# Re-timing the modulation-weight stream, output-tile order, gain-row loads and weight splits around the first mixer and both feed-forward blocks

A Trainium2 kernel in raw Bass, reviewed for correctness before it was run.

## The reference

~~~python
import jax, jax.numpy as jnp
from jax import lax
import numpy as np
D_MODEL = 1024
BATCH = 1
SEQ = 256
DEPTH = 2
CHUNK = 128
A_GROUPS = 8
A_WIDTH = 1024
A_GROUP_DIM = A_WIDTH // A_GROUPS
POOL_WINDOWS = (2, 4, 8, 16)
B_GROUPS = len(POOL_WINDOWS)
B_GROUP_DIM = 128
B_WIDTH = B_GROUPS * B_GROUP_DIM
C_WIDTH = 512
CONV_WIDTH = 3
D_HEADS = 8
HEAD_DIM = 64
D_WIDTH = D_HEADS * HEAD_DIM
ROT_DIM = HEAD_DIM // 4
ROPE_THETA = 500000.0
MOBA_BLOCK = 256
MOBA_TOPK = 3
MOBA_Q_CHUNK = 64
D_FF = 2816
N_EVEN = (DEPTH + 1) // 2
N_ODD = DEPTH // 2
EPS = 1e-6
kernel_name = "hybrid_gmlp_pool_shortconv_moba_block"
def rms_norm(x, g):
    xf = x.astype(jnp.float32)
    y = xf * lax.rsqrt(jnp.mean(xf * xf, axis=-1, keepdims=True) + EPS)
    return (y * g.astype(jnp.float32)).astype(x.dtype)
def layer_norm(x, g, b):
    xf = x.astype(jnp.float32)
    mu = jnp.mean(xf, axis=-1, keepdims=True)
    var = jnp.mean(jnp.square(xf - mu), axis=-1, keepdims=True)
    y = (xf - mu) * lax.rsqrt(var + EPS)
    return (y * g.astype(jnp.float32) + b.astype(jnp.float32)).astype(x.dtype)
def causal_dwconv(x, w):
    k = w.shape[0]
    return lax.conv_general_dilated(
        x, w[:, None, :].astype(x.dtype), window_strides=(1,), padding=[(k - 1, 0)],
        dimension_numbers=('NWC', 'WIO', 'NWC'), feature_group_count=x.shape[-1])
def spatial_gating(u, v, v_g, v_b, w_s, b_s):
    bsz, s, _ = v.shape
    v = layer_norm(v, v_g, v_b)
    vc = v.reshape(bsz, s // CHUNK, CHUNK, A_GROUPS, A_GROUP_DIM)
    causal = jnp.tril(jnp.ones((CHUNK, CHUNK), dtype=bool))
    w = jnp.where(causal, w_s, jnp.zeros((), w_s.dtype))
    mixed = jnp.einsum('gij,bnjgd->bnigd', w, vc) + b_s.T[None, None, :, :, None]
    return u * mixed.reshape(bsz, s, A_WIDTH)
def multiscale_pool(xb, pool_w, pool_scale):
    bsz, s, _ = xb.shape
    xf = xb.astype(jnp.float32).reshape(bsz, s, B_GROUPS, B_GROUP_DIM)
    cs = jnp.cumsum(xf, axis=1)
    t = jnp.arange(s)
    outs = []
    for gi, w in enumerate(POOL_WINDOWS):
        csg = cs[:, :, gi]
        lag = jnp.pad(csg[:, :s - w], ((0, 0), (w, 0), (0, 0)))
        cnt = jnp.minimum(t + 1, w).astype(jnp.float32)[None, :, None]
        outs.append((csg - lag) / cnt - xf[:, :, gi])
    pooled = jnp.stack(outs, axis=2).astype(xb.dtype)
    mixed = jnp.einsum('bsgd,gde->bsge', pooled, pool_w).reshape(bsz, s, B_WIDTH)
    return mixed * pool_scale
def partial_rotary(x, pos):
    half = ROT_DIM // 2
    inv_freq = ROPE_THETA ** (-jnp.arange(0, ROT_DIM, 2, dtype=jnp.float32) / ROT_DIM)
    ang = pos.astype(jnp.float32)[:, None, :, None] * inv_freq
    cos, sin = jnp.cos(ang), jnp.sin(ang)
    xr = x[..., :ROT_DIM].astype(jnp.float32)
    x1, x2 = xr[..., :half], xr[..., half:]
    rot = jnp.concatenate([x1 * cos - x2 * sin, x2 * cos + x1 * sin], axis=-1)
    return jnp.concatenate([rot.astype(x.dtype), x[..., ROT_DIM:]], axis=-1)
def moba_attention(q, k, v):
    bsz, nh, s, dh = q.shape
    nb = -(-s // MOBA_BLOCK)
    pad = nb * MOBA_BLOCK - s
    kp = jnp.pad(k, ((0, 0), (0, 0), (0, pad), (0, 0)))
    vp = jnp.pad(v, ((0, 0), (0, 0), (0, pad), (0, 0)))
    k_blocks = kp.reshape(bsz, nh, nb, MOBA_BLOCK, dh)
    v_blocks = vp.reshape(bsz, nh, nb, MOBA_BLOCK, dh)
    k_mean = jnp.mean(k_blocks.astype(jnp.float32), axis=3)
    topk = min(MOBA_TOPK, nb)
    scale = dh ** -0.5
    bi = jnp.arange(bsz)[:, None, None, None]
    hi = jnp.arange(nh)[None, :, None, None]
    def chunk(start):
        cur = start // MOBA_BLOCK
        qf = lax.dynamic_slice_in_dim(q, start, MOBA_Q_CHUNK, axis=2).astype(jnp.float32)
        gate = jnp.einsum('bhqd,bhnd->bhqn', qf, k_mean)
        gate = jnp.where(jnp.arange(nb) < cur, gate, -jnp.inf)
        _, idx = lax.top_k(gate, topk)
        valid = jnp.arange(topk) < cur
        k_sel = k_blocks[bi, hi, idx].astype(jnp.float32)
        v_sel = v_blocks[bi, hi, idx].astype(jnp.float32)
        s_sel = jnp.einsum('bhqd,bhqnld->bhqnl', qf, k_sel) * scale
        s_sel = jnp.where(valid[:, None], s_sel, -jnp.inf)
        k_own = lax.dynamic_slice_in_dim(kp, cur * MOBA_BLOCK, MOBA_BLOCK, axis=2).astype(jnp.float32)
        v_own = lax.dynamic_slice_in_dim(vp, cur * MOBA_BLOCK, MOBA_BLOCK, axis=2).astype(jnp.float32)
        s_own = jnp.einsum('bhqd,bhld->bhql', qf, k_own) * scale
        q_pos = start + jnp.arange(MOBA_Q_CHUNK)
        k_pos = cur * MOBA_BLOCK + jnp.arange(MOBA_BLOCK)
        s_own = jnp.where(k_pos[None, :] <= q_pos[:, None], s_own, -jnp.inf)
        logits = jnp.concatenate(
            [s_sel.reshape(bsz, nh, MOBA_Q_CHUNK, topk * MOBA_BLOCK), s_own], axis=-1)
        p = jax.nn.softmax(logits, axis=-1)
        p_sel = p[..., :topk * MOBA_BLOCK].reshape(bsz, nh, MOBA_Q_CHUNK, topk, MOBA_BLOCK)
        p_own = p[..., topk * MOBA_BLOCK:]
        o = (jnp.einsum('bhqnl,bhqnld->bhqd', p_sel, v_sel)
             + jnp.einsum('bhql,bhld->bhqd', p_own, v_own))
        return o.astype(q.dtype)
    starts = jnp.arange(s // MOBA_Q_CHUNK) * MOBA_Q_CHUNK
    out = lax.map(chunk, starts)
    return out.transpose(1, 2, 0, 3, 4).reshape(bsz, nh, s, dh)
def mixer_ab(h, w_in, v_g, v_b, w_s, b_s, pool_w, pool_scale, w_out):
    proj = h @ w_in
    u, v, xb = jnp.split(proj, [A_WIDTH, 2 * A_WIDTH], axis=-1)
    ya = spatial_gating(jax.nn.gelu(u), jax.nn.gelu(v), v_g, v_b, w_s, b_s)
    yb = multiscale_pool(xb, pool_w, pool_scale)
    return jnp.concatenate([ya, yb], axis=-1) @ w_out
def mixer_cd(h, pos, w_in, conv_w, w_out):
    bsz, s, _ = h.shape
    proj = h @ w_in
    cb, cc, cx, q, k, v = jnp.split(
        proj, [C_WIDTH, 2 * C_WIDTH, 3 * C_WIDTH, 3 * C_WIDTH + D_WIDTH, 3 * C_WIDTH + 2 * D_WIDTH], axis=-1)
    yc = cb * causal_dwconv(cc * cx, conv_w)
    def heads(t):
        return t.reshape(bsz, s, D_HEADS, HEAD_DIM).transpose(0, 2, 1, 3)
    qh = partial_rotary(heads(q), pos)
    kh = partial_rotary(heads(k), pos)
    yd = moba_attention(qh, kh, heads(v)).transpose(0, 2, 1, 3).reshape(bsz, s, D_WIDTH)
    return jnp.concatenate([yc, yd], axis=-1) @ w_out
def conv_ffn(h, w_up, conv_w, w_down):
    up = causal_dwconv(h @ w_up, conv_w)
    g, u = jnp.split(up, 2, axis=-1)
    return (jax.nn.silu(g) * u) @ w_down
def setup_inputs(seed: int = 0) -> dict:
    key = jax.random.key(seed)
    ks = jax.random.split(key, 24)
    f32 = jnp.float32
    def dense(k, shape, fan_in):
        return jax.random.normal(k, shape, f32) * (fan_in ** -0.5)
    def gain(k, shape):
        return 1.0 + 0.1 * jax.random.normal(k, shape, f32)
    x = jax.random.normal(ks[0], (BATCH, SEQ, D_MODEL), f32)
    c = jax.random.normal(ks[1], (BATCH, D_MODEL), f32)
    offset = jax.random.randint(ks[2], (BATCH,), 0, 2048, dtype=jnp.int32)
    positions = offset[:, None] + jnp.arange(SEQ, dtype=jnp.int32)[None, :]
    return {
        'x': x,
        'c': c,
        'positions': positions,
        'ab_w_in': dense(ks[3], (N_EVEN, D_MODEL, 2 * A_WIDTH + B_WIDTH), D_MODEL),
        'ab_vnorm_g': gain(ks[4], (N_EVEN, A_WIDTH)),
        'ab_vnorm_b': 0.1 * jax.random.normal(ks[5], (N_EVEN, A_WIDTH), f32),
        'ab_spatial_w': dense(ks[6], (N_EVEN, A_GROUPS, CHUNK, CHUNK), CHUNK),
        'ab_spatial_b': gain(ks[7], (N_EVEN, A_GROUPS, CHUNK)),
        'ab_pool_w': dense(ks[8], (N_EVEN, B_GROUPS, B_GROUP_DIM, B_GROUP_DIM), B_GROUP_DIM),
        'ab_pool_scale': gain(ks[9], (N_EVEN, B_WIDTH)),
        'ab_w_out': dense(ks[10], (N_EVEN, A_WIDTH + B_WIDTH, D_MODEL), A_WIDTH + B_WIDTH),
        'cd_w_in': dense(ks[11], (N_ODD, D_MODEL, 3 * C_WIDTH + 3 * D_WIDTH), D_MODEL),
        'cd_conv_w': dense(ks[12], (N_ODD, CONV_WIDTH, C_WIDTH), CONV_WIDTH),
        'cd_w_out': dense(ks[13], (N_ODD, C_WIDTH + D_WIDTH, D_MODEL), C_WIDTH + D_WIDTH),
        'ffn_w_up': dense(ks[14], (DEPTH, D_MODEL, 2 * D_FF), D_MODEL),
        'ffn_conv_w': dense(ks[15], (DEPTH, CONV_WIDTH, 2 * D_FF), CONV_WIDTH),
        'ffn_w_down': dense(ks[16], (DEPTH, D_FF, D_MODEL), D_FF),
        'ada_w': 0.02 * jax.random.normal(ks[17], (DEPTH, D_MODEL, 6 * D_MODEL), f32),
        'ada_b': 0.02 * jax.random.normal(ks[18], (DEPTH, 6 * D_MODEL), f32),
        'norm_g': gain(ks[19], (DEPTH, 4, D_MODEL)),
    }
def reference(x, c, positions, ab_w_in, ab_vnorm_g, ab_vnorm_b, ab_spatial_w, ab_spatial_b,
              ab_pool_w, ab_pool_scale, ab_w_out, cd_w_in, cd_conv_w, cd_w_out,
              ffn_w_up, ffn_conv_w, ffn_w_down, ada_w, ada_b, norm_g):
    c_act = jax.nn.silu(c)
    for i in range(DEPTH):
        mod = (c_act @ ada_w[i] + ada_b[i])[:, None, :]
        sh1, sc1, gt1, sh2, sc2, gt2 = jnp.split(mod, 6, axis=-1)
        g = norm_g[i]
        h = rms_norm(x, g[0]) * (1.0 + sc1) + sh1
        j = i // 2
        if i % 2 == 0:
            y = mixer_ab(h, ab_w_in[j], ab_vnorm_g[j], ab_vnorm_b[j], ab_spatial_w[j],
                         ab_spatial_b[j], ab_pool_w[j], ab_pool_scale[j], ab_w_out[j])
        else:
            y = mixer_cd(h, positions, cd_w_in[j], cd_conv_w[j], cd_w_out[j])
        x = x + gt1 * rms_norm(y, g[1])
        h = rms_norm(x, g[2]) * (1.0 + sc2) + sh2
        y = conv_ffn(h, ffn_w_up[i], ffn_conv_w[i], ffn_w_down[i])
        x = x + gt2 * rms_norm(y, g[3])
    return x
_drawn_inputs = setup_inputs
def setup_inputs(seed=0):
    import zlib
    import numpy as np
    out = dict(_drawn_inputs(seed))
    spreads = {}
    factors = {}
    for name, (base, spread) in spreads.items():
        noise = np.random.default_rng([zlib.crc32(name.encode()), seed]).standard_normal(out[name].shape)
        drawn = base * np.exp(spread * noise) if base else spread * noise
        out[name] = __import__('jax').numpy.asarray(drawn.astype(out[name].dtype))
    for name, factor in factors.items():
        out[name] = (out[name] * factor).astype(out[name].dtype)
    return out
~~~

## The kernel before

This version passed the check below.

Parts that the change does not touch are left out, as marked.

~~~python
from contextlib import ExitStack
import numpy as np
import concourse.bass as bass
from concourse import mybir
F32 = mybir.dt.float32
F32R = mybir.dt.float32r
BF16 = mybir.dt.bfloat16
I32 = mybir.dt.int32
ALU = mybir.AluOpType
ACT = mybir.ActivationFunctionType
AX_X = mybir.AxisListType.X
P = 128
TOK = 256
NT = TOK // P
D = 1024
KD = D // P
A_GROUPS = 8
A_WIDTH = 1024
WINDOWS = (2, 4, 8, 16)
NB = len(WINDOWS)
PAD = max(WINDOWS)
C_WIDTH = 512
HEADS = 8
HD = 64
ROT = HD // 4
HALF = ROT // 2
FF = 2816
FCH = FF // P
STEPS = FCH // 2
EPS = 1e-6
BIG = 1e30
TILE = 2048
RAW = 6
RING = 3
LO_DVE = 768
PRO = 8
AB0, FF0, CD0, FF1, END = 0, 16, 49, 65, 98
R_NORM, R_POOL, R_CONV, R_ALL = 0, 64, 68, 80
LOOP_K = 5
REST = range(LOOP_K, KD)
ADA_TILES = [(v, k) for v in (2, 3, 4) for k in range(KD)] + [(v, k) for v in (5, 6, 7) for k in REST]
ADA_AB = {3: 1, 4: 1, 5: 2, 6: 2, 7: 2, 8: 2, 9: 2, 10: 2, 11: 2, 12: 3, 13: 3, 14: 2, 15: 3}
LATE0 = 6
ADA_FF = len(ADA_TILES)
LOOP_V = (6, 7, 9, 10)
LOOP_ADDS = len(LOOP_V) + 1
ADA_TILES += [(v, k) for k in range(LOOP_K) for v in LOOP_V]
ADA_MID = len(ADA_TILES)
ADA_TILES += [(v, k) for v in (9, 10) for k in REST] + [(8, k) for k in range(KD)]
ADA_CD = {CD0 + 3: 2, CD0 + 4: 2, CD0 + 5: 2, CD0 + 6: 2, CD0 + 7: 2, CD0 + 8: 2, CD0 + 9: 2}
ADA_TILES += [(11, k) for k in REST]
LATE1 = len(REST)
ADA_FF1 = len(ADA_TILES)
Y_PAIRS = ((0, 1), (2, 3), (8, 9), (10, 11), (4, 5), (6, 7))
def added(a):
    return 2 * PRO + a + (LOOP_K if a >= ADA_MID else 0)
def val(const, i=None, per=0):
    return const if i is None else i * per + const
class Steps:
    def __init__(self, eng, sem):
        self.eng, self.sem, self.n, self.i, self.per = eng, sem, 0, None, 0
    def done(self, ins):
        ins.then_inc(self.sem, 1)
        self.n += 1
        return val(self.n, self.i, self.per)
    def wait(self, value):
# ... lines 67 to 74 left out
def trunk(nc, x, c, positions, ab_w_in, ab_vnorm_g, ab_vnorm_b, ab_spatial_w, ab_spatial_b,
          ab_pool_w, ab_pool_scale, ab_w_out, cd_w_in, cd_conv_w, cd_w_out, ffn_w_up, ffn_conv_w,
          ffn_w_down, ada_w, ada_b, norm_g, out):
    with ExitStack() as ctx:
        def sb(name, shape, dt=F32):
            return ctx.enter_context(nc.sbuf_tensor(name, shape, dt))
        def sem(name):
            return ctx.enter_context(nc.semaphore(name))
        def overlay(name, size, *groups):
            made = []
            for group in groups:
                with ExitStack() as inner:
                    made += [inner.enter_context(nc.sbuf_tensor(*t)) for t in group]
# ... lines 88 to 93 left out
        xs = sb("xs", [P, NT, D])
        hT_hi = sb("hT_hi", [P, KD, TOK], F32R)
        hT_lo = sb("hT_lo", [P, KD, TOK], F32R)
        gate = sb("gate", [P, D])
        acc = sb("acc", [P, 3, D])
# ... lines 99 to 102 left out
        ffn_cols = sb("ffn_cols", [P, 3, 2 * 2 * FCH])
        mod = sb("mod", [P, 4, 2, KD])
        cact = sb("cact", [P, KD])
        zero = sb("zero", [1, P], BF16)
        sums = sb("sums", [P, 16])
# ... lines 108 to 146 left out
        ps = ctx.enter_context(nc.psum_tensor("ps", [P, 8, 512], F32))
# ... lines 148 to 267 left out
        def _(sp):
            def weights(n, i, src, k):
# ... lines 270 to 273 left out
                elif m >= RAW:
                    sp.wait_ge(ada_step, 2 * (m - RAW) + 2)
                dst = raw[:, m % RAW, :].rearrange("p (k n) -> p k n", k=k)
                sp.dma_start(dst, src).then_inc(raw_in[m % RAW], 16)
            def ada_src(v, k):
                return ada_v[v // 6][:, k, (v % 6) * D:(v % 6 + 1) * D]
            def ada_tile(a, src):
                if a >= 2:
                    sp.wait_ge(ada_step, added(a) - 1)
                sp.dma_start(ada[:, a % 2, :], src).then_inc(ada_in[a % 2], 16)
            a_next = [0]
            def ada_tiles(count):
                for _ in range(count):
                    ada_tile(a_next[0], ada_src(*ADA_TILES[a_next[0]]))
# ... lines 288 to 293 left out
            def first_ada(m):
                if m >= RAW:
                    sp.wait_ge(ada_step, 2 * (m - RAW) + 2)
                v, k = m // 4, 2 * (m % 4)
                sp.dma_start(raw[:, m % RAW, :].rearrange("p (k n) -> p k n", k=2),
# ... lines 299 to 321 left out
            sp.dma_start(ws_raw[:, :, :], ab_spatial_w[0].rearrange("g i j -> i g j")).then_inc(ws_in, 16)
            straight(AB0, 4, ADA_AB)
            for t, src in ((vg, ab_vnorm_g[0]), (vb, ab_vnorm_b[0])):
                sp.dma_start(t[:, :], src.partition_broadcast(P)).then_inc(ab_in, 16)
            sp.dma_start(bs[:, :, :].rearrange("p g i -> p (g i)"),
                         ab_spatial_b[0].rearrange("g i -> (g i)").partition_broadcast(P)).then_inc(ab_in, 16)
            sp.dma_start(pool_w[:, :, :], ab_pool_w[0].rearrange("g d e -> d g e")).then_inc(ab_in, 16)
            straight(4, 10, ADA_AB)
            sp.wait_ge(h_done, 4)
            sp.dma_start(gate[:, :], norm_g[0, 1].partition_broadcast(P)).then_inc(grow_in, 16)
            straight(10, FF0, ADA_AB)
            def ffn(l, base):
                table = (ADA_AB, {})[l]
                def up(s_col, n, i):
                    weights(n, i, up_w[l][:, :, s_col], KD)
                def step_weights(c, i, first):
                    up(bass.ds(val(256 * first, i, 512), 256), c, i)
                    up(bass.ds(val(FF + 256 * first, i, 512), 256), c + 1, i)
                    weights(c + 2, i, down_w[l][:, bass.ds(val(2 * first - 2, i, 4), 2), :], 2)
                def loop_ada(i, r, k):
                    def src(v):
                        return ada_v[1 if v > 5 else 0][:, k, (v % 6) * D:(v % 6 + 1) * D].rearrange("p o n -> p (o n)")
                    if l == 0:
                        first = added(ADA_FF)
                        for j in range(2):
                            sp.wait_ge(ada_step, val(first - 1 + 2 * r + j, i, LOOP_ADDS))
                            slot = (ADA_FF + j) % 2
                            sp.dma_start(ada[:, slot, :], src(LOOP_V[2 * r + j])).then_inc(ada_in[slot], 16)
                        if r == 0:
                            sp.wait_ge(ada_step, val(first - 2, i, LOOP_ADDS))
                            sp.dma_start(ada[:, 2, :], src(5)).then_inc(ada_in[2], 16)
                    elif r == 0:
                        sp.wait_ge(ada_step, val(added(ADA_FF1), i, 1))
                        sp.dma_start(ada[:, 2, :], src(11)).then_inc(ada_in[2], 16)
                def last_k():
                    return slice(LOOP_K - 1, LOOP_K)
                up(slice(0, 256), base, None)
                ada_tiles(table.get(base - 3, 0))
                up(slice(FF, FF + 256), base + 1, None)
                ada_tiles(table.get(base - 2, 0))
                step_weights(base + 2, None, 1)
                ada_tiles(table.get(base - 1, 0) + table.get(base, 0) + table.get(base + 1, 0) + (LATE0, LATE1)[l])
                with sp.Fori(0, 4) as i:
                    for r in range(2):
                        loop_ada(i, r, bass.ds(i, 1))
                        step_weights(base + 5 + 3 * r, i, 2 + r)
                loop_ada(LOOP_K - 1, 0, last_k())
                step_weights(base + 29, None, STEPS - 1)
                loop_ada(LOOP_K - 1, 1, last_k())
                weights(base + 32, None, down_w[l][:, 2 * STEPS - 2:2 * STEPS, :], 2)
                if l == 0:
                    weights(CD0, None, mixer_tile(CD0), 4)
                    weights(CD0 + 1, None, mixer_tile(CD0 + 1), 4)
            ffn(0, FF0)
            a_next[0] = ADA_MID
            straight(CD0 + 2, FF1, ADA_CD)
            ffn(1, FF1)
            for t in range(NT):
                sp.wait_ge(x_ready, 2 * 3 + t + 1)
                sp.dma_start(out_v[:, t, :], xs[:, t, :]).then_inc(out_done, 16)
            sp.wait_ge(out_done, 16 * NT)
        @block.gpsimd
        def _(pool):
            st = Steps(pool, pool_step)
            def split_lo(n, i=None):
                pool.wait_ge(hi_done, val(n + 1, i, 6))
                pool.tensor_tensor(w_lo[:, n % RING, LO_DVE:TILE], raw[:, (n + PRO) % RAW, LO_DVE:TILE],
                                   w_hi[:, n % RING, LO_DVE:TILE].bitcast(F32), ALU.subtract).then_inc(lo_pool, 1)
            def inv_rms(src, dst, scale):
                st.link(pool.tensor_scalar(dst, src, scale, EPS, ALU.mult, ALU.add))
                return pool.tensor_tensor(dst, dst, nhalf[:, 0:1], ALU.pow)
            def boundary(r):
                for t in range(NT):
                    pool.wait_ge(sq_done, 4 * r + t + 3)
                    j = 4 * r + t + 2
                    inv_rms(sums[:, j:j + 1], rstd[:, j:j + 1], 1.0 / D).then_inc(rs_done, 1)
                if r < 3:
                    norm(r + 1)
            def norm(m):
                for t in range(NT):
                    pool.wait_ge(sq_done, 4 * m + t + 1)
                    j = 4 * m + t
                    inv_rms(sums[:, j:j + 1], rstd[:, j:j + 1], 1.0 / D).then_inc(rs_done, 1)
            def start_acc(*vs):
                for v in vs:
                    last = st.done(pool.memset(acc_of[v], 0.0))
                for v in vs:
                    st.wait(last)
                    pool.dma_start(acc_of[v][0:1, :], ada_b[v // 6:v // 6 + 1, (v % 6) * D:(v % 6 + 1) * D]).then_inc(bias_in[v], 16)
            st.link(pool.memset(ident[:, :], 0.0))
# ... lines 412 to 424 left out
            for n in range(3):
                split_lo(n)
            pool.wait_ge(col_ps, 2)
            start_acc(3, 4)
            for n in range(3, 6):
                split_lo(n)
            pool.wait_ge(v_var, 1)
            for t in range(NT):
                inv_rms(v_mv[:, t, 1:2], rstd[:, 16 + t:17 + t], 1.0).then_inc(v_rstd, 1)
            split_lo(6)
            split_lo(7)
            split_lo(8)
            pool.wait_ge(px_ready, 3)
            W = PAD + TOK
            st.link(pool.tensor_tensor(pool_a[:, :, 1:W], pool_x[:, :, 1:W], pool_x[:, :, 0:W - 1], ALU.add))
            st.link(pool.tensor_tensor(pool_b[:, :, 3:W], pool_a[:, 1:4, 3:W], pool_a[:, 1:4, 1:W - 2], ALU.add))
            st.link(pool.tensor_tensor(pool_a[:, 2:4, 7:W], pool_b[:, 1:3, 7:W], pool_b[:, 1:3, 3:W - 4], ALU.add))
            pool.tensor_tensor(pool_b[:, 2:3, 15:W], pool_a[:, 3:4, 15:W], pool_a[:, 3:4, 7:W - 8], ALU.add).then_inc(window_sums, 1)
            split_lo(9)
            for n in range(10, FF0 + 2):
                split_lo(n)
                if n == 14:
                    pool.wait_ge(gate_ps, 1)
                    start_acc(5)
                    pool.wait_ge(y_ready, 4)
                    start_acc(6, 7)
            boundary(0)
            pool.wait_ge(col_ps, 4)
            start_acc(9, 10)
            def ffn(l, base):
                with pool.Fori(0, 5) as i:
                    for c in range(6):
                        split_lo(base + 2 + c, i)
                split_lo(base + 32)
                if l == 0:
                    split_lo(base + 33)
                    split_lo(base + 34)
            ffn(0, FF0)
            boundary(1)
            pool.wait_ge(gate_ps, 2)
            start_acc(8)
            pool.wait_ge(col_ps, 6)
            st.link(pool.memset(mask[:, :], 0.0))
            for b in (0, 2):
                m = mask[:, b * P:(b + 1) * P]
                pool.affine_select(out=m, in_=m, compare_op=ALU.is_ge, fill=BIG, base=0, pattern=[[-1, P]],
                                   channel_multiplier=1).then_inc(mask_ready, 1)
            for n in range(CD0 + 2, FF1 + 2):
                split_lo(n)
            boundary(2)
            pool.wait_ge(gate_ps, 3)
            start_acc(11)
            ffn(1, FF1)
            boundary(3)
        @block.scalar
        def _(act):
            st = Steps(act, act_step)
            def split_hi(n, i=None):
                m = n + PRO
                act.wait_ge(raw_in[m % RAW], val(16 * (m // RAW + 1), i, 16))
# ... lines 485 to 487 left out
            def squares_of_x(m):
                for t in range(NT):
                    if m == 0:
                        act.wait_ge(x_in, 16)
                    else:
                        act.wait_ge(x_ready, 2 * (m - 1) + t + 1)
                    j = 4 * m + t
# ... lines 495 to 505 left out
            def squares_of_y(r):
                for t in range(NT):
                    if t == 0:
                        act.wait_ge(y_ps, r + 1)
                    else:
                        act.wait_ge(tile_used, (FF0, CD0, FF1, END)[r])
                    j = 4 * r + t + 2
                    junk = hT_lo[:, 4 * t:4 * t + 4, :].rearrange("p k t -> p (k t)")
                    act.activation(junk, y_of(t), ACT.Square, accum_out=sums[:, j:j + 1]).then_inc(sq_done, 1)
            def gain_row(r):
                act.wait_ge(h_done, 4 * (r + 1))
                act.dma_start(gate[:, :], norm_g[r // 2, 1 + 2 * (r % 2)].partition_broadcast(P)).then_inc(grow_in, 16)
            act.wait_ge(cT_ps, 1)
            act.activation(cact[:, :], ps[:, 4, 0:KD], ACT.Silu).then_inc(cact_ready, 1)
            act.wait_ge(rowsT_ps, 1)
            act.activation(cols[:, :], ps[:, 0, 0:R_ALL], ACT.Copy).then_inc(small_ready, 1)
            act.activation(ffn_cols[:, :, :].rearrange("p t k -> p (t k)"), ps[:, 1, 0:12 * FCH], ACT.Copy).then_inc(small_ready, 1)
            squares_of_x(0)
            split_hi(0)
            shift_scale(0)
            split_hi(1)
            act.wait_ge(wsT_ps, 1)
            act.activation(wsT[:, :, :].rearrange("p (b g) i -> p b (g i)", b=2), ps[:, 6:8, :], ACT.Copy).then_inc(wsT_ready, 1)
            split_hi(2)
            for n in range(AB0, FF0):
                if n < FF0 - 1 and n not in (1, 3):
                    split_hi(n + RING)
                if n == 2:
                    act.wait_ge(angles_ready, 1)
                    act.activation(trig[:, :, :, :].rearrange("p s t j -> p (s t j)"),
                                   turns_f[:, :, :].rearrange("p s j -> p (s j)"), ACT.Sin).then_inc(trig_ready, 1)
                if n == 1 or n == 3:
# ... lines 538 to 540 left out
                    act.activation(vn[:, :, 512 * h:512 * h + 512], ps[:, b:b + 2, :], ACT.Gelu_apprx_tanh).then_inc(v_ready, 1)
                    split_hi(n + RING)
                if n in (4, 5):
                    act.wait_ge(tile_used, n + 1)
# ... lines 545 to 558 left out
            def ffn(l, base):
# ... lines 560 to 562 left out
                    for h in range(2):
                        act.wait_ge(tile_used, val(base + 3 * k + h, i, 6))
                        for a in range(2):
                            col = 2 * FCH * l + FCH * h + 2 * k + a
                            ins = act.activation(cbuf[:, par, h, a * TOK:(a + 1) * TOK],
                                                 ps[:, 2 * par + h, a * TOK:(a + 1) * TOK], ACT.Copy,
                                                 scale=ffn_cols[:, W2, bass.ds(val(col, i, 4), 1)])
                        ins.then_inc(tap_done, 1)
                def silu(k, i, par):
                    act.wait_ge(up_free, val(26 * l + 4 + 2 * k + 1, i, 4))
                    act.activation(cbuf[:, par, 0, :], cbuf[:, par, 0, :], ACT.Silu).then_inc(silu_done, 1)
                split_hi(base + 2)
                act.wait_ge(tile_used, base + 2)
                with act.Fori(0, 5) as i:
                    for r in range(2):
                        taps(r, i, r)
                        split_hi(base + 3 + 3 * r, i)
                        silu(r, i, r)
                        split_hi(base + 4 + 3 * r, i)
                        split_hi(base + 5 + 3 * r, i)
                taps(10, None, 0)
                silu(10, None, 0)
                if l == 0:
                    split_hi(base + 33)
                    split_hi(base + 34)
            squares_of_y(0)
            squares_of_x(1)
            shift_scale(1)
            gain_row(1)
            ffn(0, FF0)
            squares_of_y(1)
            squares_of_x(2)
            shift_scale(2)
            gain_row(2)
            split_hi(CD0 + 2)
            def exps(h):
                act.wait_ge(min_ready, h + 1)
                for q in range(NT):
                    s = prob[:, h % 2, (0, P)[q]:(P, 3 * P)[q]]
                    ins = act.activation(s, s, ACT.Exp, scale=-1.0, bias=s_min[:, h % 2, q:q + 1],
                                         accum_out=s_sum[:, h % 2, q:q + 1])
                ins.then_inc(exp_done, 1)
            def move_probT(h):
                act.wait_ge(probT_ps, h + 1)
                if h >= 2:
                    act.wait_ge(pv_ps, h - 1)
                act.activation(probT[:, h % 2, :], ps[:, 6 + h % 2, 0:3 * P], ACT.Copy).then_inc(probT_ready, 1)
# ... lines 610 to 617 left out
            for n in range(16):
                if n < 15:
                    split_hi(CD0 + n + RING)
                used = CD0 + n + 1
                if n in (1, 3, 5):
                    act.wait_ge(tile_used, used)
                    b = (4, 6, 0)[n // 2]
                    dst = vs[:, :, :] if n == 5 else qk[:, n // 2, :, :]
                    act.activation(dst, ps[:, b:b + 2, :], ACT.Copy).then_inc(qkv_s, 1)
                if n == 6:
# ... lines 628 to 650 left out
                if n == 10:
                    ctaps(1)
                    move_probT(4)
                    move_probT(5)
                    exps(6)
                    exps(7)
                if n == 11:
                    move_probT(6)
                    move_probT(7)
            squares_of_y(2)
            squares_of_x(3)
            shift_scale(3)
            gain_row(3)
            ffn(1, FF1)
            squares_of_y(3)
        @block.tensor
        def _(pe):
            def need(n, i=None):
                pe.wait_ge(hi_done, val(n + 1, i, 6))
                pe.wait_ge(lo_dve, val(n + 1, i, 6))
                pe.wait_ge(lo_pool, val(n + 1, i, 6))
            def tile_T(n, bank, i=None):
                need(n, i)
                hi, lo = as_k8(w_hi, n % RING), as_k8(w_lo, n % RING)
                for a in range(2):
                    o = ps[:, bank, a * TOK:(a + 1) * TOK]
                    f = slice(a * P, (a + 1) * P)
                    for k in range(KD):
                        pe.matmul(o, hi[:, k, f], hT_hi[:, k, :], start=(k == 0), stop=False)
                        pe.matmul(o, hi[:, k, f], hT_lo[:, k, :], start=False, stop=False)
                        ins = pe.matmul(o, lo[:, k, f], hT_hi[:, k, :], start=False, stop=(k == KD - 1))
                ins.then_inc(tile_used, 1)
            def tile_M(n, bank):
                need(n)
                hi, lo = as_k4(w_hi, n % RING), as_k4(w_lo, n % RING)
                kh = (n - (CD0 if n >= CD0 else 0)) % 2
                for t in range(NT):
                    o = ps[:, bank + t, :]
                    f = slice(t * P, (t + 1) * P)
                    for k in range(4):
                        kk = 4 * kh + k
                        if n in (AB0, AB0 + 1, CD0, CD0 + 1) and t == 0 and k % 2 == 0:
                            pe.wait_ge(h_done, (0 if n < CD0 else 8) + kk // 2 + 1)
                        pe.matmul(o, hT_hi[:, kk, f], hi[:, k, :], start=(kk == 0), stop=False)
                        pe.matmul(o, hT_hi[:, kk, f], lo[:, k, :], start=False, stop=False)
                        ins = pe.matmul(o, hT_lo[:, kk, f], hi[:, k, :], start=False, stop=(kk == KD - 1))
                ins.then_inc(tile_used, 1)
            def tile_Y(n, y_hi, y_lo, first, last, i=None, done=None):
# ... lines 699 to 712 left out
            def column(v, col):
                for k in range(KD):
                    f = slice(k * P, (k + 1) * P)
                    ins = pe.matmul(ps[:, col[0], col[1] + k:col[1] + k + 1], acc_of[v][:, f], ones[:, 0:1], start=True, stop=True)
# ... lines 717 to 732 left out
            pe.wait_ge(c_in, 16)
            pe.transpose(ps[:, 4, 0:KD], c_rows[:, :], ident[0:KD, 0:KD]).then_inc(cT_ps, 1)
            pe.wait_ge(rows_in, 16 * 5)
            pe.transpose(ps[:, 0, 0:R_ALL], small_rows[:, :], ident[0:R_ALL, 0:R_ALL])
# ... lines 737 to 742 left out
            for v in range(2):
                pe.wait_ge(ada_step, 8 * (v + 1))
                column(v, (5, KD * v))
            pe.wait_ge(ws_masked, 1)
            for g in range(A_GROUPS):
# ... lines 748 to 783 left out
            pe.wait_ge(y_ready, 2)
            mix(3, 1)
            pe.wait_ge(yb_f, 1)
            for n in range(10, FF0):
                pair = Y_PAIRS[n - 10]
                if pair[0] >= 8:
                    pe.wait_ge(yb_ready, 1)
                    y_hi, y_lo = yTb_hi[:, pair[0] - 8:pair[0] - 6, :], yTb_lo[:, pair[0] - 8:pair[0] - 6, :]
                else:
                    pe.wait_ge(y_ready, pair[0] // 2 + 1)
                    y_hi, y_lo = yTa_hi[:, pair[0]:pair[0] + 2, :], yTa_lo[:, pair[0]:pair[0] + 2, :]
                tile_Y(n, y_hi, y_lo, n == 10, n == FF0 - 1)
                if n == 11:
                    pe.wait_ge(ada_step, 2 * PRO + 8)
                    pe.wait_ge(y_ready, 3)
                    gate_rows(2)
                if n == 12:
                    pe.wait_ge(ada_step, 2 * PRO + 16)
                    pe.wait_ge(gu_ready, 4)
                    column(3, (0, 0))
                if n == 13:
                    pe.wait_ge(ada_step, 2 * PRO + 24)
                    column(4, (0, KD))
            def ffn(l, base):
                first = 26 * l
                pe.wait_ge(x_ready, 4 * l + 2)
                for b in range(4):
                    pe.matmul(ps[:, 4 + b, :], zero[:, :], zero[:, 0:1].to_broadcast([1, 512]), start=True, stop=False)
                for h in range(2):
                    need(base + h)
                    pe.wait_ge(up_free, first + h + 1)
                for a in range(2):
                    f = slice(a * P, (a + 1) * P)
                    for k in range(KD):
                        if a == 0 and k % 2 == 0:
                            pe.wait_ge(h_done, 8 * l + 4 + k // 2 + 1)
                        for h in range(2):
# ... lines 821 to 823 left out
                            pe.matmul(o, hi[:, k, f], hT_lo[:, k, :], start=False, stop=False)
                            ins = pe.matmul(o, lo[:, k, f], hT_hi[:, k, :], start=False, stop=(k == KD - 1))
                            if a == 1 and k == KD - 1:
                                ins.then_inc(tile_used, 1)
                with pe.Fori(0, 5) as i:
                    for r in range(2):
                        q = 1 - r
                        for h in range(2):
                            pe.wait_ge(up_free, val(first + 2 * (1 + r) + h + 1, i, 4))
                            tile_T(base + 2 + 3 * r + h, 2 * q + h, i)
                        pe.wait_ge(aT_ready, val(13 * l + 3 + r, i, 2))
                        tile_Y(base + 4 + 3 * r, yTa_hi[:, 2 * r:2 * r + 2, :], yTa_lo[:, 2 * r:2 * r + 2, :], False, False, i)
                pe.wait_ge(ada_step, added(ADA_FF) + LOOP_K * LOOP_ADDS if l == 0 else added(ADA_FF1) + LOOP_K)
                pe.wait_ge(up_free, first + 4 + 20)
                gate_rows(5 if l == 0 else 11)
                if l == 0:
                    pe.wait_ge(up_free, first + 4 + 22)
                    for z, v in enumerate((6, 7)):
                        column(v, (0, KD * z))
                pe.wait_ge(aT_ready, 13 * l + 13)
                tile_Y(base + 32, yTa_hi[:, 0:2, :], yTa_lo[:, 0:2, :], False, True)
            transpose_x(1)
            ffn(0, FF0)
            pe.wait_ge(mod_ready, 3)
            pe.wait_ge(gate_ready, 2)
# ... lines 849 to 879 left out
            for n in range(2):
                tile_M(CD0 + n, 4)
            for n in range(2, 4):
                tile_M(CD0 + n, 6)
            pe.wait_ge(hf_done, 12)
            for n in range(4, 6):
                tile_M(CD0 + n, 0)
            tile_T(CD0 + 6, 2)
            transpose_qk(0)
            transpose_qk(1)
            tile_T(CD0 + 7, 3)
            pe.wait_ge(qkT_ready, 2)
            scores(0)
            scores(1)
            pe.wait_ge(qkv_s, 3)
            tile_T(CD0 + 8, 0)
            for h in (0, 1):
                transpose_p(h)
# ... lines 898 to 917 left out
            for n in range(12, 16):
# ... lines 919 to 924 left out
                if n == 12:
                    values(6)
                    values(7)
                    pe.wait_ge(ada_step, added(ADA_FF1 - LATE1))
                    gate_rows(8)
                if n == 13:
# ... lines 931 to 937 left out
        def _(dve):
            st = Steps(dve, dve_step)
            a_next = [0]
            def split_lo(n, i=None):
                dve.wait_ge(hi_done, val(n + 1, i, 6))
                dve.tensor_tensor(w_lo[:, n % RING, 0:LO_DVE], raw[:, (n + PRO) % RAW, 0:LO_DVE],
                                  w_hi[:, n % RING, 0:LO_DVE].bitcast(F32), ALU.subtract).then_inc(lo_dve, 1)
            def ada_add(dst, src, k, before):
                if before is not None:
                    dve.wait_ge(ada_step, before)
                dve.scalar_tensor_tensor(dst, src, k, dst, ALU.mult, ALU.add).then_inc(ada_step, 1)
            def ada_tiles(count):
                for _ in range(count):
                    a = a_next[0]
# ... lines 952 to 1022 left out
            for m in range(PRO):
# ... lines 1024 to 1029 left out
                if m == 5:
                    norm(0)
            split_lo(0)
            dve.wait_ge(col_ps, 2)
            dve.wait_ge(small_ready, 1)
            shift_and_scale(0, (5, 0)).then_inc(mod_ready, 1)
            split_h(0)
            split_lo(1)
            dve.wait_ge(wsT_ps, 1)
            dve.memset(pool_x[:, :, 0:PAD], 0.0).then_inc(px_ready, 1)
            constants()
            split_lo(2)
            def mixed(j):
                bank = (3, 1)[j % 2]
                dve.wait_ge(mix_ps, j + 1)
# ... lines 1045 to 1055 left out
            def window_means():
                W = PAD + TOK
# ... lines 1058 to 1068 left out
            for n in range(AB0, FF0):
# ... lines 1070 to 1079 left out
                    for t in range(NT):
                        dve.wait_ge(v_rstd, t + 1)
                        last = st.done(dve.tensor_scalar(vn[:, t, :], vn[:, t, :], v_mv[:, t, 0:1], rstd[:, 16 + t:17 + t],
                                                         ALU.subtract, ALU.mult))
                    st.wait(last)
                    st.link(dve.tensor_tensor(vn[:, :, :], vn[:, :, :], vg[:, None, :].to_broadcast([P, NT, D]), ALU.mult))
                    dve.tensor_tensor(vn[:, :, :], vn[:, :, :], vb[:, None, :].to_broadcast([P, NT, D]), ALU.add).then_inc(vn_ready, 1)
                if n == 7:
                    window_means()
                if n == 8:
                    mixed(0)
                    mixed(1)
                if n == 10:
                    mixed(3)
                    dve.wait_ge(yb_f, 1)
                    split_both(tmp[:, :, :], yTb_hi[:, :, :], yTb_lo[:, :, :], yb_ready)
                if n < FF0 - 1:
                    split_lo(n + RING)
                    ada_tiles(ADA_AB.get(n + RING, 0))
                if n == 9:
                    mixed(2)
                if n == 13:
                    gate_mul(0)
                if n == 15:
                    dve.wait_ge(col_ps, 4)
                    shift_and_scale(1, (0, 0)).then_inc(mod_ready, 1)
            def ffn(l, base):
                def conv(k, i, par):
                    for h in range(2):
                        dve.wait_ge(tap_done, val(22 * l + 2 * k + h + 1, i, 4))
                        for back in (1, 2):
                            for a in range(2):
                                col = 2 * FCH * l + FCH * h + 2 * k + a
                                o = cbuf[:, par, h, a * TOK + back:(a + 1) * TOK]
# ... lines 1114 to 1130 left out
                def loop_ada(i, r, j):
                    k = cact[:, bass.ds(i, 1)]
                    if l == 0 and j < 2:
                        a = ADA_FF + 2 * r + j
                        dve.wait_ge(ada_in[a % 2], val(16 * (a // 2 + 1), i, 32))
                        ada_add(acc_of[LOOP_V[2 * r + j]], ada[:, a % 2, :], k, val(added(ADA_FF) + 3 * r + j, i, LOOP_ADDS))
                    elif l == 0 and r == 0:
                        dve.wait_ge(ada_in[2], val(16, i, 16))
                        ada_add(acc_of[5], ada[:, 2, :], k, val(added(ADA_FF) + 2, i, LOOP_ADDS))
                    elif l == 1 and r == 0 and j == 0:
                        dve.wait_ge(ada_in[2], val(16 * (LOOP_K + 1), i, 16))
                        ada_add(acc_of[11], ada[:, 2, :], k, val(added(ADA_FF1), i, 1))
                dve.sem_inc(up_free, 4)
                dve.sem_inc(aT_ready, 2)
                split_lo(base + 2)
                ada_tiles((LATE0, LATE1)[l])
                if l == 0:
                    for v in (9, 10):
                        dve.wait_ge(bias_in[v], 16)
                with dve.Fori(0, 5) as i:
                    st.enter(i, 2 * 8)
                    for r in range(2):
                        conv(r, i, r)
                        split_lo(base + 3 + 3 * r, i)
                        loop_ada(i, r, 0)
                        gated(r, i, r)
                        split_lo(base + 4 + 3 * r, i)
                        loop_ada(i, r, 1)
                        split_lo(base + 5 + 3 * r, i)
                        loop_ada(i, r, 2)
                    st.leave(5)
                conv(10, None, 0)
                gated(10, None, 0)
                gate_mul(2 * l + 1)
                if l == 0:
                    split_lo(base + 33)
                    split_lo(base + 34)
            residual(0)
            norm(1)
            split_h(1)
            ffn(0, FF0)
            dve.wait_ge(col_ps, 6)
            shift_and_scale(2, (0, 0)).then_inc(mod_ready, 1)
            residual(1)
            norm(2)
            split_h(2)
            split_lo(CD0 + 2)
            a_next[0] = ADA_MID
            def rotate(z):
                dve.wait_ge(qkv_s, z + 1)
                if z == 0:
                    dve.wait_ge(trig_ready, 1)
                else:
                    dve.wait_ge(rot_done, 1)
                v = qk[:, z, :, :].rearrange("p t (h d) -> p t h d", h=HEADS)
                x1, x2 = v[:, :, :, 0:HALF], v[:, :, :, HALF:ROT]
                sin = trig[:, 0, :, None, :].to_broadcast([P, NT, HEADS, HALF])
                cos = trig[:, 1, :, None, :].to_broadcast([P, NT, HEADS, HALF])
                t = [tmp[:, j, 0:P].rearrange("p (t h d) -> p t h d", t=NT, h=HEADS) for j in range(4)]
                for o, u, w in ((t[0], x1, cos), (t[1], x2, sin), (t[2], x2, cos), (t[3], x1, sin)):
# ... lines 1191 to 1224 left out
            def gated_input(j):
                dve.wait_ge(ccs_ready, j + 1)
                dve.wait_ge(tile_used, CD0 + 8 + 3 * j)
                if j:
                    dve.wait_ge(yc_ready, j)
                dve.tensor_tensor(cm[:, :, :].rearrange("p a t -> p (a t)"), ccs[:, :, :].rearrange("p a t -> p (a t)"),
                                  ps[:, 3, :], ALU.mult).then_inc(cm_ready, 1)
            def gated_conv(j):
                dve.wait_ge(ctap_done, j + 1)
                for back in (1, 2):
# ... lines 1235 to 1238 left out
                    st.wait(last)
                dve.wait_ge(tile_used, CD0 + 9 + 3 * j)
                f = cy[:, :, :].rearrange("p a t -> p (a t)")
                st.link(dve.tensor_tensor(f, f, ps[:, 0, :], ALU.mult))
# ... lines 1243 to 1276 left out
_INS = ["x", "c", "positions", "ab_w_in", "ab_vnorm_g", "ab_vnorm_b", "ab_spatial_w", "ab_spatial_b", "ab_pool_w",
        "ab_pool_scale", "ab_w_out", "cd_w_in", "cd_conv_w", "cd_w_out", "ffn_w_up", "ffn_conv_w", "ffn_w_down",
        "ada_w", "ada_b", "norm_g"]
def kernel(**inputs):
# ... lines 1281 to 1284 left out
    for name in _INS:
        a = np.ascontiguousarray(inputs[name])
        arrays[f"in_{name}"] = a
        args.append(nc.dram_tensor(f"in_{name}", a.shape, mybir.dt.from_np(a.dtype), kind="ExternalInput").ap())
    out = nc.dram_tensor("out", (1, TOK, D), F32, kind="ExternalOutput").ap()
# ... lines 1290 to 1293 left out
~~~

## The change

The change takes work off the busy end of the first mixer. The last three `ada` tiles of modulation vector 5 move to the tail of the first feed-forward loop as `TAIL0`, where the gate needs them. The mixer's output pairs are reordered so that `mixed(2)` and `mixed(3)` finish earlier and the pooled pairs come later. One weight split per block boundary moves off the path to the next norm, gain rows move behind the next weight split, and ScalarE splits the next weight tile before applying the convolution taps.

~~~diff
--- before.py
+++ after.py
@@ -37,22 +37,24 @@
 AB0, FF0, CD0, FF1, END = 0, 16, 49, 65, 98
 R_NORM, R_POOL, R_CONV, R_ALL = 0, 64, 68, 80
 LOOP_K = 5
 REST = range(LOOP_K, KD)
-ADA_TILES = [(v, k) for v in (2, 3, 4) for k in range(KD)] + [(v, k) for v in (5, 6, 7) for k in REST]
-ADA_AB = {3: 1, 4: 1, 5: 2, 6: 2, 7: 2, 8: 2, 9: 2, 10: 2, 11: 2, 12: 3, 13: 3, 14: 2, 15: 3}
+ADA_TILES = [(v, k) for v in (2, 3, 4) for k in range(KD)] + [(v, k) for v in (6, 7) for k in REST]
+ADA_AB = {3: 1, 4: 1, 5: 2, 6: 2, 7: 2, 8: 2, 9: 2, 10: 2, 11: 2, 12: 3, 13: 3, 14: 2}
 LATE0 = 6
 ADA_FF = len(ADA_TILES)
 LOOP_V = (6, 7, 9, 10)
 LOOP_ADDS = len(LOOP_V) + 1
 ADA_TILES += [(v, k) for k in range(LOOP_K) for v in LOOP_V]
 ADA_MID = len(ADA_TILES)
+ADA_TILES += [(5, k) for k in REST]
+TAIL0 = len(REST)
 ADA_TILES += [(v, k) for v in (9, 10) for k in REST] + [(8, k) for k in range(KD)]
 ADA_CD = {CD0 + 3: 2, CD0 + 4: 2, CD0 + 5: 2, CD0 + 6: 2, CD0 + 7: 2, CD0 + 8: 2, CD0 + 9: 2}
 ADA_TILES += [(11, k) for k in REST]
 LATE1 = len(REST)
 ADA_FF1 = len(ADA_TILES)
-Y_PAIRS = ((0, 1), (2, 3), (8, 9), (10, 11), (4, 5), (6, 7))
+Y_PAIRS = ((0, 1), (2, 3), (4, 5), (8, 9), (10, 11), (6, 7))
 def added(a):
     return 2 * PRO + a + (LOOP_K if a >= ADA_MID else 0)
 def val(const, i=None, per=0):
     return const if i is None else i * per + const
@@ -364,17 +366,20 @@
                 with sp.Fori(0, 4) as i:
                     for r in range(2):
                         loop_ada(i, r, bass.ds(i, 1))
                         step_weights(base + 5 + 3 * r, i, 2 + r)
+                if l == 0:
+                    a_next[0] = ADA_MID
                 loop_ada(LOOP_K - 1, 0, last_k())
                 step_weights(base + 29, None, STEPS - 1)
                 loop_ada(LOOP_K - 1, 1, last_k())
+                if l == 0:
+                    ada_tiles(TAIL0)
                 weights(base + 32, None, down_w[l][:, 2 * STEPS - 2:2 * STEPS, :], 2)
                 if l == 0:
                     weights(CD0, None, mixer_tile(CD0), 4)
                     weights(CD0 + 1, None, mixer_tile(CD0 + 1), 4)
             ffn(0, FF0)
-            a_next[0] = ADA_MID
             straight(CD0 + 2, FF1, ADA_CD)
             ffn(1, FF1)
             for t in range(NT):
                 sp.wait_ge(x_ready, 2 * 3 + t + 1)
@@ -395,8 +400,9 @@
                     pool.wait_ge(sq_done, 4 * r + t + 3)
                     j = 4 * r + t + 2
                     inv_rms(sums[:, j:j + 1], rstd[:, j:j + 1], 1.0 / D).then_inc(rs_done, 1)
                 if r < 3:
+                    split_lo((FF0, CD0, FF1)[r] + 1)
                     norm(r + 1)
             def norm(m):
                 for t in range(NT):
                     pool.wait_ge(sq_done, 4 * m + t + 1)
@@ -440,9 +446,9 @@
             st.link(pool.tensor_tensor(pool_b[:, :, 3:W], pool_a[:, 1:4, 3:W], pool_a[:, 1:4, 1:W - 2], ALU.add))
             st.link(pool.tensor_tensor(pool_a[:, 2:4, 7:W], pool_b[:, 1:3, 7:W], pool_b[:, 1:3, 3:W - 4], ALU.add))
             pool.tensor_tensor(pool_b[:, 2:3, 15:W], pool_a[:, 3:4, 15:W], pool_a[:, 3:4, 7:W - 8], ALU.add).then_inc(window_sums, 1)
             split_lo(9)
-            for n in range(10, FF0 + 2):
+            for n in range(10, FF0 + 1):
                 split_lo(n)
                 if n == 14:
                     pool.wait_ge(gate_ps, 1)
                     start_acc(5)
@@ -457,9 +463,8 @@
                         split_lo(base + 2 + c, i)
                 split_lo(base + 32)
                 if l == 0:
                     split_lo(base + 33)
-                    split_lo(base + 34)
             ffn(0, FF0)
             boundary(1)
             pool.wait_ge(gate_ps, 2)
             start_acc(8)
@@ -468,9 +473,9 @@
             for b in (0, 2):
                 m = mask[:, b * P:(b + 1) * P]
                 pool.affine_select(out=m, in_=m, compare_op=ALU.is_ge, fill=BIG, base=0, pattern=[[-1, P]],
                                    channel_multiplier=1).then_inc(mask_ready, 1)
-            for n in range(CD0 + 2, FF1 + 2):
+            for n in range(CD0 + 2, FF1 + 1):
                 split_lo(n)
             boundary(2)
             pool.wait_ge(gate_ps, 3)
             start_acc(11)
@@ -571,13 +576,14 @@
                 def silu(k, i, par):
                     act.wait_ge(up_free, val(26 * l + 4 + 2 * k + 1, i, 4))
                     act.activation(cbuf[:, par, 0, :], cbuf[:, par, 0, :], ACT.Silu).then_inc(silu_done, 1)
                 split_hi(base + 2)
+                gain_row(2 * l + 1)
                 act.wait_ge(tile_used, base + 2)
                 with act.Fori(0, 5) as i:
                     for r in range(2):
+                        split_hi(base + 3 + 3 * r, i)
                         taps(r, i, r)
-                        split_hi(base + 3 + 3 * r, i)
                         silu(r, i, r)
                         split_hi(base + 4 + 3 * r, i)
                         split_hi(base + 5 + 3 * r, i)
                 taps(10, None, 0)
@@ -587,15 +593,14 @@
                     split_hi(base + 34)
             squares_of_y(0)
             squares_of_x(1)
             shift_scale(1)
-            gain_row(1)
             ffn(0, FF0)
             squares_of_y(1)
             squares_of_x(2)
             shift_scale(2)
+            split_hi(CD0 + 2)
             gain_row(2)
-            split_hi(CD0 + 2)
             def exps(h):
                 act.wait_ge(min_ready, h + 1)
                 for q in range(NT):
                     s = prob[:, h % 2, (0, P)[q]:(P, 3 * P)[q]]
@@ -659,9 +664,8 @@
                     move_probT(7)
             squares_of_y(2)
             squares_of_x(3)
             shift_scale(3)
-            gain_row(3)
             ffn(1, FF1)
             squares_of_y(3)
         @block.tensor
         def _(pe):
@@ -792,17 +796,17 @@
                 else:
                     pe.wait_ge(y_ready, pair[0] // 2 + 1)
                     y_hi, y_lo = yTa_hi[:, pair[0]:pair[0] + 2, :], yTa_lo[:, pair[0]:pair[0] + 2, :]
                 tile_Y(n, y_hi, y_lo, n == 10, n == FF0 - 1)
-                if n == 11:
+                if n == 12:
                     pe.wait_ge(ada_step, 2 * PRO + 8)
                     pe.wait_ge(y_ready, 3)
                     gate_rows(2)
-                if n == 12:
+                if n == 13:
                     pe.wait_ge(ada_step, 2 * PRO + 16)
                     pe.wait_ge(gu_ready, 4)
                     column(3, (0, 0))
-                if n == 13:
+                if n == 14:
                     pe.wait_ge(ada_step, 2 * PRO + 24)
                     column(4, (0, KD))
             def ffn(l, base):
                 first = 26 * l
@@ -832,9 +836,9 @@
                             pe.wait_ge(up_free, val(first + 2 * (1 + r) + h + 1, i, 4))
                             tile_T(base + 2 + 3 * r + h, 2 * q + h, i)
                         pe.wait_ge(aT_ready, val(13 * l + 3 + r, i, 2))
                         tile_Y(base + 4 + 3 * r, yTa_hi[:, 2 * r:2 * r + 2, :], yTa_lo[:, 2 * r:2 * r + 2, :], False, False, i)
-                pe.wait_ge(ada_step, added(ADA_FF) + LOOP_K * LOOP_ADDS if l == 0 else added(ADA_FF1) + LOOP_K)
+                pe.wait_ge(ada_step, added(ADA_MID + TAIL0) if l == 0 else added(ADA_FF1) + LOOP_K)
                 pe.wait_ge(up_free, first + 4 + 20)
                 gate_rows(5 if l == 0 else 11)
                 if l == 0:
                     pe.wait_ge(up_free, first + 4 + 22)
@@ -1088,18 +1092,18 @@
                     window_means()
                 if n == 8:
                     mixed(0)
                     mixed(1)
+                if n == 9:
+                    mixed(2)
+                    mixed(3)
                 if n == 10:
-                    mixed(3)
                     dve.wait_ge(yb_f, 1)
                     split_both(tmp[:, :, :], yTb_hi[:, :, :], yTb_lo[:, :, :], yb_ready)
                 if n < FF0 - 1:
                     split_lo(n + RING)
                     ada_tiles(ADA_AB.get(n + RING, 0))
-                if n == 9:
-                    mixed(2)
-                if n == 13:
+                if n == 14:
                     gate_mul(0)
                 if n == 15:
                     dve.wait_ge(col_ps, 4)
                     shift_and_scale(1, (0, 0)).then_inc(mod_ready, 1)
@@ -1144,9 +1148,9 @@
                 dve.sem_inc(aT_ready, 2)
                 split_lo(base + 2)
                 ada_tiles((LATE0, LATE1)[l])
                 if l == 0:
-                    for v in (9, 10):
+                    for v in (5, 9, 10):
                         dve.wait_ge(bias_in[v], 16)
                 with dve.Fori(0, 5) as i:
                     st.enter(i, 2 * 8)
                     for r in range(2):
@@ -1158,8 +1162,11 @@
                         loop_ada(i, r, 1)
                         split_lo(base + 5 + 3 * r, i)
                         loop_ada(i, r, 2)
                     st.leave(5)
+                if l == 0:
+                    a_next[0] = ADA_MID
+                    ada_tiles(TAIL0)
                 conv(10, None, 0)
                 gated(10, None, 0)
                 gate_mul(2 * l + 1)
                 if l == 0:
@@ -1174,9 +1181,8 @@
             residual(1)
             norm(2)
             split_h(2)
             split_lo(CD0 + 2)
-            a_next[0] = ADA_MID
             def rotate(z):
                 dve.wait_ge(qkv_s, z + 1)
                 if z == 0:
                     dve.wait_ge(trig_ready, 1)
~~~

## The check

The check is the build for the chip, then a run in the instruction-level simulator with its race detector on. The run must end, and the outputs must be finite and agree with the reference within bounds. The ways it can end:

A. it passes
B. a data race: two accesses to the same memory (SBUF, PSUM or DRAM) that nothing orders, a PSUM bank conflict among them
C. a semaphore race: a wait that different increments can meet, or an increment or clear that is not ordered with a wait and can change what the wait sees
D. deadlock or hang: instructions wait on each other for ever, whether the build finds the cycle, the simulator stops, or the run times out
E. NaN or inf turns up in an output or on the way
F. wrong values: finite, but they differ from the reference by more than the check allows
G. a read of memory that was never written or still holds another tile's data, or an access out of bounds
H. the build refuses the kernel: no space, an operand or instruction that the hardware rules do not allow, or a check of the builder such as low-precision accumulation
I. the chip stops the program with an error

## The review, before the run

**Tile bookkeeping.** `ADA_TILES` now starts with 24 + 6 = 30 tiles. `ADA_AB` sums to 24 and `LATE0` is 6, so `ADA_FF` = 30 and `ADA_MID` = 50. `added(30)` = 46, and five trips of five adds bring `ada_step` to 71 = `added(50)`. `ADA_CD` still covers 14 tiles and `LATE1` covers 3. The parity of `ADA_FF` changed, but `16 * (a // 2 + 1)` gives 256 for both a = 30 and a = 31. Each slot has 15 earlier loads, so these waits are right.

**Loop slots on the sync engine.** The waits `first - 1 + 2 * r + j` and `first - 2`, with 5 per trip, still match the previous user of each of the three `ada` slots.

**Feed-forward tail, block 0 (least trusted).** The sync engine now runs `loop_ada(LOOP_K - 1, 1, last_k())`, then `ada_tiles(TAIL0)`, then `weights(base + 32, ...)`. The three tail tiles are a = 50, 51, 52 on two slots, and each waits with `sp.wait_ge(ada_step, added(a) - 1)`, that is for 70, 71 and 72.

- 70 is reached in VectorE trip i = 4, r = 1, after `loop_ada(i, 1, 0)`. This needs only `split_lo(base + 30)`, whose weights were already issued.
- 71 is reached after `loop_ada(i, 1, 1)`, which needs `split_lo(base + 31)`. That is also available.
- 72 needs the add of tile 50. VectorE performs it in `ada_tiles(TAIL0)`, after its `Fori(0, 5)`.

The last instruction group of that `Fori` is `split_lo(base + 5 + 3 * r, i)`. With r = 1 and i = 4 it is tile base + 8 + 24 = base + 32 = 48, and it waits for `hi_done` >= 49. ScalarE's 49th split is `split_hi(base + 32)`, which waits for `raw_in[2]` >= 160 (m = 56, `m // 6 + 1` = 10). Only `weights(base + 32)` supplies that tenth load, and it stands behind the wait for 72 in the sync engine's in-order stream.

The cycle is therefore: sync waits for tile 50's add, VectorE waits for tile 48's hi split, ScalarE waits for tile 48's load, and that load waits for sync. Exactly 71 adds exist before this point, so no other increment breaks it. Earlier code kept its `ada_tiles` calls behind the weights, for example `ada_tiles(table.get(base - 3, 0))` after `up(slice(0, 256), base, None)`. The old tail had no `ada` tile between the loop and `weights(base + 32)`.

**PE gate for vector 5.** `added(ADA_MID + TAIL0)` = 74 covers all eight k of vector 5, so the count is right.

**Bias rows.** VectorE waits for `bias_in[5]` before the loop, since vector 5 is now first added there. This is safe.

**Mixer reorder.** `mixed(3)` needs `mix(3, 1)`, which waits for `y_ready` >= 2. `mixed(1)` gives that at n = 8, and nothing shown makes that path need `split_lo(12)`. `gate_rows(2)` after tile 12 precedes `gate_mul(0)` at n = 14. The pool's `start_acc(5)` still waits for `gate_ps`.

**Boundary split.** The pool engine's `split_lo((FF0, CD0, FF1)[r] + 1)` is removed from the neighbouring ranges once each. The `lo_pool` order is kept.

**ScalarE reorder.** From the second trip on, `split_hi(base + 3 + 3 * r)` needs no later tile than the `taps` that follow it. Its first two instances need only tiles base and base + 3, which do not wait on those taps. `gain_row(2 * l + 1)` still waits for `h_done`, so the old gate has been read.

**Shapes and numerics.** No operand shape or dtype changes. The sum for vector 5 keeps its terms in the same kind of accumulation.

Unseen lines (`weights`, `mixer_tile`, `acc_of`) leave a small chance of an earlier race or of weights in the old pair order.

A 3%, B 2%, C 1%, D 91%, E 0.5%, F 1.5%, G 0.5%, H 0.3%, I 0.2%

Forecast: D

## The result

The version deadlocked.

~~~text
DeadlockException: Deadlock detected!
simulate(): machine quiescent with 18 timeline(s) still parked — deadlock:
  core 0 I-1076: parked on SemWait { wait: SyncWait { sync_type: semaphore, id: 102, ant_name: Some("raw_in2"), wait_mode: sem_ge_reg, wait_value: None, wait_reg: Some("Activation_tmp_1025") }, receive_overhead_ns: 4 }
  core 0 I-2530: parked on SemWait { wait: SyncWait { sync_type: semaphore, id: 134, ant_name: Some("ada_step"), wait_mode: sem_ge_imm, wait_value: Some(74), wait_reg: None }, receive_overhead_ns: 12 }
  core 0 I-337: parked on SemWait { wait: SyncWait { sync_type: semaphore, id: 134, ant_name: Some("ada_step"), wait_mode: sem_ge_imm, wait_value: Some(72), wait_reg: None }, receive_overhead_ns: 0 }
  core 0 I-4401: parked on SemWait { wait: SyncWait { sync_type: semaphore, id: 130, ant_name: Some("hi_done"), wait_mode: sem_ge_reg, wait_value: None, wait_reg: Some("DVE_tmp_4398") }, receive_overhead_ns: 7 }
  core 0 I-4402: parked on DeviceAcquire { device: Engine { engine: DVE, component: WAIT_STAGE }, role: OTHER, parts: DeviceParts { mask: 65535, mode: 0 } }
  core 0 I-698: parked on SemWait { wait: SyncWait { sync_type: semaphore, id: 130, ant_name: Some("hi_done"), wait_mode: sem_ge_imm, wait_value: Some(49), wait_reg: None }, receive_overhead_ns: 35 }
  core 0 I-700: parked on DeviceAcquire { device: Engine { engine: Pool, component: WAIT_STAGE }, role: OTHER, parts: DeviceParts { mask: 65535, mode: 0 } }
  core 0 I-702: parked on DeviceAcquire { device: Engine { engine: Pool, component: WAIT_STAGE }, role: OTHER, parts: DeviceParts { mask: 65535, mode: 0 } }
  core 0 I-704: parked on DeviceAcquire { device: Engine { engine: Pool, component: WAIT_STAGE }, role: OTHER, parts: DeviceParts { mask: 65535, mode: 0 } }
  core 0 I-706: parked on DeviceAcquire { device: Engine { engine: Pool, component: WAIT_STAGE }, role: OTHER, parts: DeviceParts { mask: 65535, mode: 0 } }
  core 0 I-708: parked on DeviceAcquire { device: Engine { engine: Pool, component: WAIT_STAGE }, role: OTHER, parts: DeviceParts { mask: 65535, mode: 0 } }
  core 0 I-710: parked on DeviceAcquire { device: Engine { engine: Pool, component: WAIT_STAGE }, role: OTHER, parts: DeviceParts { mask: 65535, mode: 0 } }
  core 0 I-712: parked on DeviceAcquire { device: Engine { engine: Pool, component: WAIT_STAGE }, role: OTHER, parts: DeviceParts { mask: 65535, mode: 0 } }
  core 0 I-714: parked on DeviceAcquire { device: Engine { engine: Pool, component: WAIT_STAGE }, role: OTHER, parts: DeviceParts { mask: 65535, mode: 0 } }
[cut]
~~~

## The repair

A later version passed the same check. Against the failing version:

~~~diff
--- before.py
+++ after.py
@@ -366,22 +366,21 @@
                 with sp.Fori(0, 4) as i:
                     for r in range(2):
                         loop_ada(i, r, bass.ds(i, 1))
                         step_weights(base + 5 + 3 * r, i, 2 + r)
                 if l == 0:
                     a_next[0] = ADA_MID
                 loop_ada(LOOP_K - 1, 0, last_k())
                 step_weights(base + 29, None, STEPS - 1)
                 loop_ada(LOOP_K - 1, 1, last_k())
+                weights(base + 32, None, down_w[l][:, 2 * STEPS - 2:2 * STEPS, :], 2)
                 if l == 0:
                     ada_tiles(TAIL0)
-                weights(base + 32, None, down_w[l][:, 2 * STEPS - 2:2 * STEPS, :], 2)
-                if l == 0:
                     weights(CD0, None, mixer_tile(CD0), 4)
                     weights(CD0 + 1, None, mixer_tile(CD0 + 1), 4)
             ffn(0, FF0)
             straight(CD0 + 2, FF1, ADA_CD)
             ffn(1, FF1)
             for t in range(NT):
                 sp.wait_ge(x_ready, 2 * 3 + t + 1)
                 sp.dma_start(out_v[:, t, :], xs[:, t, :]).then_inc(out_done, 16)
             sp.wait_ge(out_done, 16 * NT)
~~~

## Why

The fault is the place of `ada_tiles(TAIL0)` in the sync engine's stream for the first feed-forward block. There it stands before `weights(base + 32, None, down_w[l][:, 2 * STEPS - 2:2 * STEPS, :], 2)`. On VectorE, the adds of the same three tiles stand after the `Fori(0, 5)`. The last split inside that loop needs the weights that sync has yet to load.

**Counts.** `ADA_FF` is 30 and `ADA_MID` is 50. Before the loop `ada_step` reaches 2 * 8 + 30 = 46. Five trips of `LOOP_ADDS` = 5 bring it to 71. The tail tiles are a = 50, 51 and 52, with `added(a)` = 71, 72 and 73. `sp.wait_ge(ada_step, added(a) - 1)` therefore asks for 70, 71 and 72. The first two are met inside the loop. The third is not: tile 52 shares slot `a % 2` = 0 with tile 50 and must wait until tile 50 has been added.

**The cycle, in code order.**

- Sync: the wait for 72 comes first and the load of tile `base + 32` = 48 second.
- ScalarE: the last split of its loop, `split_hi(base + 5 + 3 * r, i)` with r = 1 and i = 4, is 16 + 8 + 24 = 48. Here m = 56, so it waits on `raw_in[2]` for 16 * 10 = 160, which only the load of tile 48 can complete.
- VectorE: `split_lo` of tile 48 in the loop comes first and waits for `hi_done` >= 49. The add of tile 50 comes second.

So sync waits for VectorE, VectorE for ScalarE, and ScalarE for a load that sync has not issued.

**The message.** The parked wait `ada_step` at `Some(72)` is sync at tile 52. Its earlier wait for 71 has passed, so VectorE has made the last add of trip i = 4, and its register wait on `hi_done` can only be tile 48. The wait for `Some(49)` on `hi_done` is the pool engine's `split_lo(base + 32)`. As pool has left its loop, tiles up to 47 are split, and ScalarE's wait on `raw_in2` is tile 48. The wait for `Some(74)` is the tensor engine at `added(ADA_MID + TAIL0)`. Pool and the tensor engine are victims and hold nothing in the cycle. The entries on `WAIT_STAGE` name the DVE and Pool engines, both of which have a blocked wait in the list.

**The repair.** It moves the `weights(base + 32, ...)` line above `ada_tiles(TAIL0)`. The load of tile 48 is then issued before the wait for 72. ScalarE splits it, VectorE leaves its loop and adds tile 50, and `ada_step` reaches 72. This cures the cycle and leaves every wait value and slot guard as it was, and the later version passed the check. The loads of `CD0` and `CD0 + 1` still follow the tail tiles. That is harmless here, because VectorE reaches `split_lo(base + 33)` only after its tail adds.

Joining the two `if l == 0:` blocks has no effect of its own. For l = 1 the order of loads does not change. The other edits of the failing version (mixer order, gain rows, boundary splits) remain in the passing one and are not part of the fault.

**Not settled.** The list of parked timelines is cut, and register wait values and the engines of I-337, I-698 and I-2530 are not printed. Those are inferred from the counts. Whether a tail of two tiles would have run in the faulty place was not run, though its waits, 70 and 71, are met inside the loop.

## On a chip

The same waits would hang a chip, because the cycle lies in the instruction streams and not in the checker's rules. This rests on the code and on the Trainium skill's "Trainium Architecture — The Big Picture", which gives each engine its own stream and semaphores as the only synchronisation. "Debugging Trainium Hangs" there names unsatisfiable semaphore waits as a usual cause; no run on a chip is shown.

## The review in hindsight

The review was right in cause and letter. The deciding step was to write out the three waits, "70, 71 and 72", ask where each count is reached, and find that "72 needs the add of tile 50" while VectorE is still held at tile 48 inside its `Fori(0, 5)`. The tool's values 72, 49, 74 and `raw_in2` match its numbers.

This sentence is inaccurate: "The old tail had no `ada` tile between the loop and `weights(base + 32)`." After the sync engine's `Fori(0, 4)` the old code already ran `loop_ada(LOOP_K - 1, 0, last_k())` and `loop_ada(LOOP_K - 1, 1, last_k())`, which issue `ada` loads ahead of that line. They were harmless because their highest wait, 49 - 1 + 2 + 1 + 4 * 5 = 71 in the old code, where `ADA_FF` is 33 and the loop starts at 49 (68 in the failing version, where it starts at 46), is met by VectorE in the first half of trip i = 4, before `split_lo` of tile 48. What matters is the largest count waited for ahead of the weights, and not whether any `ada` load stands there. The forecast did not depend on that sentence.

## What to carry to other kernels

When loads of two kinds share one in-order issuing engine, moving one kind ahead of the other needs a check of every wait it brings along. For each wait, find the instruction that makes the count, and list what that engine must finish first; nothing in that list may depend on a load issued later in the same stream. With a two-slot buffer, try at least the third item of a new burst, because the first two can be met by older work, as 70 and 71 were here. Correct totals do not show this: the counts in this kernel agreed and it still deadlocked.
